# A change to a kernel

A Trainium2 kernel in Tile. Each change is traced through the code before it is run; then its result is given, and at the end why.

## The reference

~~~python
import math
import jax, jax.numpy as jnp
from jax import lax
import numpy as np
D_MODEL = 1024
BATCH = 1
SEQ = 512
DEPTH = 2
GRID_W = 64
ROPE_THETA = 10000.0
Q_BLOCK = 128
CHUNK = 128
LN_EPS = 1e-5
A_HEADS = 4
A_QK_DIM = 32
A_V_DIM = 64
A_WIDTH = A_HEADS * A_V_DIM
B_HEADS = 8
B_KV_HEADS = 2
B_HEAD_DIM = 64
B_GROUP = B_HEADS // B_KV_HEADS
B_WIDTH = B_HEADS * B_HEAD_DIM
C_GROUPS = 4
C_GROUP_DIM = 64
C_WIDTH = C_GROUPS * C_GROUP_DIM
MIX_WIDTH = A_WIDTH + B_WIDTH + C_WIDTH
A_QK_COLS = A_HEADS * 2 * A_QK_DIM
B_KV_COLS = B_KV_HEADS * B_HEAD_DIM
IN_SPLITS = (A_QK_COLS, A_QK_COLS, A_WIDTH, B_WIDTH, B_KV_COLS, B_KV_COLS, C_WIDTH, C_WIDTH)
IN_COLS = sum(IN_SPLITS)
IN_OFFSETS = tuple(int(o) for o in np.cumsum(IN_SPLITS)[:-1])
FFN_HIDDEN = -(-8 * D_MODEL // (3 * 256)) * 256
DEEPNORM_ALPHA = (2 * DEPTH) ** 0.25
DEEPNORM_BETA = (8 * DEPTH) ** -0.25
kernel_name = 'hymba_style_diffattn_gqa_axial_gmlp_deepnorm_encoder'
def layer_norm(x, g, b):
    xf = x.astype(jnp.float32)
    mu = jnp.mean(xf, axis=-1, keepdims=True)
    var = jnp.mean(jnp.square(xf - mu), axis=-1, keepdims=True)
    return ((xf - mu) * lax.rsqrt(var + LN_EPS) * g.astype(jnp.float32) + b.astype(jnp.float32)).astype(x.dtype)
def rms_norm(x, g):
    xf = x.astype(jnp.float32)
    ms = jnp.mean(jnp.square(xf), axis=-1, keepdims=True)
    return (xf * lax.rsqrt(ms + LN_EPS) * g.astype(jnp.float32)).astype(x.dtype)
def rope_cos_sin(pos, dim):
    inv = 1.0 / (ROPE_THETA ** (jnp.arange(0, dim, 2, dtype=jnp.float32) / dim))
    ang = pos.astype(jnp.float32)[:, None] * inv[None, :]
    ang = jnp.concatenate([ang, ang], axis=-1)
    return jnp.cos(ang), jnp.sin(ang)
def rotate_half(x):
    x1, x2 = jnp.split(x, 2, axis=-1)
    return jnp.concatenate([-x2, x1], axis=-1)
def apply_rope(x, cos, sin):
    shape = (cos.shape[0],) + (1,) * (x.ndim - 3) + (cos.shape[1],)
    cos = cos.reshape(shape)
    sin = sin.reshape(shape)
    return (x * cos + rotate_half(x) * sin).astype(x.dtype)
def apply_axial_rope(x, cos_r, sin_r, cos_c, sin_c):
    x_row, x_col = jnp.split(x, 2, axis=-1)
    return jnp.concatenate([apply_rope(x_row, cos_r, sin_r), apply_rope(x_col, cos_c, sin_c)], axis=-1)
def sweep_query_blocks(fn, q):
    bsz, s = q.shape[:2]
    nb = s // Q_BLOCK
    qb = jnp.moveaxis(q.reshape((bsz, nb, Q_BLOCK) + q.shape[2:]), 1, 0)
    out = lax.map(fn, qb)
    out = jnp.moveaxis(out, 0, 1)
    return out.reshape((bsz, s) + out.shape[3:])
def diff_attention(q, k, v, lam):
    scale = A_QK_DIM ** -0.5
    def block(qb):
        s = jnp.einsum('bqhcd,bkhcd->bhcqk', qb, k).astype(jnp.float32) * scale
        p = jax.nn.softmax(s, axis=-1)
        w = (p[:, :, 0] - lam * p[:, :, 1]).astype(v.dtype)
        return jnp.einsum('bhqk,bkhd->bqhd', w, v)
    return sweep_query_blocks(block, q)
def gqa_attention(q, k, v):
    scale = B_HEAD_DIM ** -0.5
    def block(qb):
        s = jnp.einsum('bqhgd,bkhd->bhgqk', qb, k).astype(jnp.float32) * scale
        p = jax.nn.softmax(s, axis=-1).astype(v.dtype)
        return jnp.einsum('bhgqk,bkhd->bqhgd', p, v)
    return sweep_query_blocks(block, q)
def chunked_spatial_gating(u, v, w_s, b_s, g, beta):
    bsz, s, _ = v.shape
    v = layer_norm(v, g, beta)
    vc = v.reshape(bsz, s // CHUNK, CHUNK, C_GROUPS, C_GROUP_DIM)
    mixed = jnp.einsum('gpq,bnqgd->bnpgd', w_s, vc) + b_s.T[None, None, :, :, None]
    return u * mixed.reshape(bsz, s, C_WIDTH)
def setup_inputs(seed: int = 0) -> dict:
    key = jax.random.key(seed)
    ks = jax.random.split(key, 20)
    nrm = jax.random.normal
    f32 = jnp.float32
    def gain(k, shape):
        return 1.0 + 0.02 * nrm(k, shape, f32)
    def bias(k, shape):
        return 0.02 * nrm(k, shape, f32)
    return {
        'x': nrm(ks[0], (BATCH, SEQ, D_MODEL), f32),
        'w_in': nrm(ks[1], (DEPTH, D_MODEL, IN_COLS), f32) * D_MODEL ** -0.5,
        'w_out': nrm(ks[2], (DEPTH, MIX_WIDTH, D_MODEL), f32) * (MIX_WIDTH ** -0.5 * DEEPNORM_BETA),
        'lam_qk': 0.1 * nrm(ks[3], (DEPTH, 4, A_QK_DIM), f32),
        'a_subln_g': gain(ks[4], (DEPTH, A_V_DIM)),
        'b_q_norm_g': gain(ks[5], (DEPTH, B_HEAD_DIM)),
        'b_k_norm_g': gain(ks[6], (DEPTH, B_HEAD_DIM)),
        'c_ln_g': gain(ks[7], (DEPTH, C_WIDTH)),
        'c_ln_b': bias(ks[8], (DEPTH, C_WIDTH)),
        'c_w_s': nrm(ks[9], (DEPTH, C_GROUPS, CHUNK, CHUNK), f32) * CHUNK ** -0.5,
        'c_b_s': gain(ks[10], (DEPTH, C_GROUPS, CHUNK)),
        'ln1_g': gain(ks[11], (DEPTH, D_MODEL)),
        'ln1_b': bias(ks[12], (DEPTH, D_MODEL)),
        'w_gate': nrm(ks[13], (DEPTH, D_MODEL, FFN_HIDDEN), f32) * D_MODEL ** -0.5,
        'w_up': nrm(ks[14], (DEPTH, D_MODEL, FFN_HIDDEN), f32) * D_MODEL ** -0.5,
        'w_down': nrm(ks[15], (DEPTH, FFN_HIDDEN, D_MODEL), f32) * (FFN_HIDDEN ** -0.5 * DEEPNORM_BETA),
        'ln2_g': gain(ks[16], (DEPTH, D_MODEL)),
        'ln2_b': bias(ks[17], (DEPTH, D_MODEL)),
    }
def reference(x, w_in, w_out, lam_qk, a_subln_g, b_q_norm_g, b_k_norm_g, c_ln_g, c_ln_b,
              c_w_s, c_b_s, ln1_g, ln1_b, w_gate, w_up, w_down, ln2_g, ln2_b):
    bsz, s, _ = x.shape
    rows = s // GRID_W
    t = jnp.arange(s, dtype=jnp.int32)
    row_id = jnp.repeat(jnp.arange(rows, dtype=jnp.int32), GRID_W)
    col_id = jnp.tile(jnp.arange(GRID_W, dtype=jnp.int32), rows)
    cos_a, sin_a = rope_cos_sin(t, A_QK_DIM)
    cos_r, sin_r = rope_cos_sin(row_id, B_HEAD_DIM // 2)
    cos_c, sin_c = rope_cos_sin(col_id, B_HEAD_DIM // 2)
    for l in range(DEPTH):
        lam_init = 0.8 - 0.6 * math.exp(-0.3 * l)
        h = jnp.einsum('bsd,de->bse', x, w_in[l])
        a_q, a_k, a_v, b_q, b_k, b_v, c_u, c_v = jnp.split(h, IN_OFFSETS, axis=-1)
        a_q = apply_rope(a_q.reshape(bsz, s, A_HEADS, 2, A_QK_DIM), cos_a, sin_a)
        a_k = apply_rope(a_k.reshape(bsz, s, A_HEADS, 2, A_QK_DIM), cos_a, sin_a)
        a_v = a_v.reshape(bsz, s, A_HEADS, A_V_DIM)
        lq = lam_qk[l].astype(jnp.float32)
        lam = jnp.exp(jnp.sum(lq[0] * lq[1])) - jnp.exp(jnp.sum(lq[2] * lq[3])) + lam_init
        a_o = diff_attention(a_q, a_k, a_v, lam)
        a_o = (rms_norm(a_o, a_subln_g[l]) * (1.0 - lam_init)).reshape(bsz, s, A_WIDTH)
        b_q = rms_norm(b_q.reshape(bsz, s, B_KV_HEADS, B_GROUP, B_HEAD_DIM), b_q_norm_g[l])
        b_q = apply_axial_rope(b_q, cos_r, sin_r, cos_c, sin_c)
        b_k = rms_norm(b_k.reshape(bsz, s, B_KV_HEADS, B_HEAD_DIM), b_k_norm_g[l])
        b_k = apply_axial_rope(b_k, cos_r, sin_r, cos_c, sin_c)
        b_v = b_v.reshape(bsz, s, B_KV_HEADS, B_HEAD_DIM)
        b_o = gqa_attention(b_q, b_k, b_v).reshape(bsz, s, B_WIDTH)
        c_o = chunked_spatial_gating(jax.nn.gelu(c_u), jax.nn.gelu(c_v),
                                     c_w_s[l], c_b_s[l], c_ln_g[l], c_ln_b[l])
        mix = jnp.einsum('bse,ed->bsd', jnp.concatenate([a_o, b_o, c_o], axis=-1), w_out[l])
        x = layer_norm(DEEPNORM_ALPHA * x + mix, ln1_g[l], ln1_b[l])
        hid = jax.nn.silu(jnp.einsum('bsd,df->bsf', x, w_gate[l])) * jnp.einsum('bsd,df->bsf', x, w_up[l])
        ffn = jnp.einsum('bsf,fd->bsd', hid, w_down[l])
        x = layer_norm(DEEPNORM_ALPHA * x + ffn, ln2_g[l], ln2_b[l])
    return x
_drawn_inputs = setup_inputs
def setup_inputs(seed=0):
    import zlib
    import numpy as np
    out = dict(_drawn_inputs(seed))
    spreads = {}
    factors = {'lam_qk': 4.083,
     'a_subln_g': 8.0,
     'b_q_norm_g': 8.0,
     'b_k_norm_g': 8.0,
     'c_ln_g': 8.0,
     'c_ln_b': 8.0,
     'c_b_s': 8.0}
    for name, (base, spread) in spreads.items():
        noise = np.random.default_rng([zlib.crc32(name.encode()), seed]).standard_normal(out[name].shape)
        drawn = base * np.exp(spread * noise) if base else spread * noise
        out[name] = __import__('jax').numpy.asarray(drawn.astype(out[name].dtype))
    for name, factor in factors.items():
        out[name] = (out[name] * factor).astype(out[name].dtype)
    return out
~~~

## The kernel

This version passes the check below.

~~~python
import math
import os
import numpy as np
import concourse.bacc as bacc
import concourse.bass as bass
import concourse.tile as tile
from concourse import mybir
from concourse.bass_utils import run_bass_kernel_spmd
from concourse.masks import make_identity
F32 = mybir.dt.float32
F32R = mybir.dt.float32r
AF = mybir.ActivationFunctionType
ALU = mybir.AluOpType
AX = mybir.AxisListType
PSUM = bass.MemoryType.PSUM
P = 128
D = 1024
T = 512
NT = T // P
DEPTH = 2
FFN = 2816
NF = FFN // P
KD = D // P
EPS = 1e-5
ALPHA = (2 * DEPTH) ** 0.25
NTAIL = 3
def r(ap):
    return ap.bitcast(F32R)
class Trunk:
    def __init__(self, nc, tc, dram, pool, psum):
        self.nc, self.tc, self.d, self.pool = nc, tc, dram, pool
        sb = lambda name, n: pool.tile([P, n], F32, name=name)
        self.X = sb("X", NT * D).rearrange("p (t d) -> p t d", t=NT)
        self.XT = sb("XT", 2 * KD * T)
        self.xT = [self.XT[:, i * KD * T:(i + 1) * KD * T].rearrange("p (k t) -> p k t", k=KD) for i in range(2)]
        self.GB = sb("GB", 2 * D)
        self.nring, self.nraw = 8, 2
        RING = sb("RING", self.nring * 1024)
        self.ring = [RING[:, i * 1024:(i + 1) * 1024] for i in range(self.nring)]
        RAW = sb("RAW", self.nraw * 1024)
        self.raw = [RAW[:, i * 1024:(i + 1) * 1024] for i in range(self.nraw)]
        self.rawi = 0
        self.ident = sb("ident", P)
        self.identr = sb("identr", P)
        self.tabs = sb("tabs", 4 * NT * 64)
        self.st = st = sb("st", 480)
        self.banks = [psum.tile([P, T], F32, name=f"bank{i}") for i in range(8)]
        make_identity(nc, self.ident)
        nc.vector.tensor_copy(out=r(self.identr), in_=self.ident)
        self.mhalf = st[:, 0:8]
        nc.vector.memset(self.mhalf, -0.5)
        tab = self.tabs.rearrange("p (a t d) -> p a t d", a=4, t=NT)
        self.cosA, self.sinA, self.cosB, self.sinB = (tab[:, i] for i in range(4))
    def region(self, tag, name, n):
        return self.pool.tile([P, n], F32, tag=tag, name=name)
    def start_layer(self, l):
        self.mixAC = self.region("r0", f"mixAC{l}", 4096).rearrange("p (h k t) -> p h k t", h=2, k=4)
        rope = self.region("r1a", f"rope{l}", 2048).rearrange("p (i t) -> p i t", i=4)
        self.t1, self.t2, self.sq = [rope[:, 0], rope[:, 1]], rope[:, 2], rope[:, 3]
        self.nat = self.region("r1b", f"nat{l}", 2048)
        self.qkA = [self.region(f"qk{i}", f"qkA{i}{l}", 4096).rearrange("p (a m t) -> p a m t", a=2, m=4) for i in range(2)]
        self.kT = self.region("kT", f"kT{l}", 2048).rearrange("p (a t) -> p a t", a=4)
        va = self.region("va", f"va{l}", 2048)
        self.V = va[:, 0:1536].rearrange("p (t d) -> p t d", t=NT)
        self.oT = va[:, 1536:2048]
        we = self.region("we", f"we{l}", 6144)
        self.E = we[:, 4096:6144]
        self.tk = [self.E[:, 256 * i:256 * (i + 1)].rearrange("p (t d) -> p t d", t=NT) for i in range(2)]
        ht = lambda off, n: we[:, off:off + n]
        self.Wall = ht(0, 4096)
        self.W = [ht(2048 * i, 2048).rearrange("p (k q) -> p k q", k=NT) for i in range(2)]
        self.uv = ht(0, 2048).rearrange("p (t d) -> p t d", t=NT)
        self.vn = ht(2048, 1024).rearrange("p (t d) -> p t d", t=NT)
        self.co = ht(3072, 1024).rearrange("p (t d) -> p t d", t=NT)
    def start_q_b(self, l):
        self.qTB = self.region("qk0", f"qTB{l}", 4096).rearrange("p (h t) -> p h t", h=8)
    def start_mix_b(self, l):
        self.mixB = [self.region(t, f"mixB{t}{l}", 2048).rearrange("p (k t) -> p k t", k=4) for t in ("r1a", "r1b")]
    def start_ffn(self, l):
        slots = []
        for tag, n in (("r0", 4096), ("r1a", 2048), ("r1b", 2048), ("qk0", 4096), ("qk1", 4096), ("kT", 2048), ("we", 6144)):
            t = self.region(tag, f"ffn{tag}{l}", n)
            slots += [t[:, i * 1024:(i + 1) * 1024] for i in range(n // 1024)]
        self.hT, self.extra = slots[:NF], slots[NF:]
        self.SG = self.region("va", f"sg{l}", 2048)
    def mix(self, kk):
        if kk < 4:
            return [self.mixAC[:, i, kk] for i in range(2)]
        return [self.mixB[i][:, kk - 4] for i in range(2)]
    def mm(self, out, lhs, rhs, start, stop):
        nc = self.nc
        lh, ll = r(lhs[0]), r(lhs[1])
        rh, rl = r(rhs[0]), r(rhs[1])
        nc.tensor.matmul(out, lh, rh, start=start, stop=False)
        nc.tensor.matmul(out, lh, rl, start=False, stop=False)
        nc.tensor.matmul(out, ll, rh, start=False, stop=stop)
    def put(self, dst, src):
        nc = self.nc
        nc.scalar.copy(out=r(dst[0]), in_=src)
        nc.vector.tensor_tensor(out=r(dst[1]), in0=src, in1=dst[0], op=ALU.subtract)
    def load(self, src, slots, raw=None):
        nc = self.nc
        hi, lo = slots
        if raw is None:
            raw = self.raw[self.rawi % self.nraw]
            self.rawi += 1
        nc.sync.dma_start(out=raw, in_=src)
        self.put([hi, lo], raw)
        return [hi, lo]
def build(nc, tc, d, ctx_pools):
    pool, psum = ctx_pools
    k = Trunk(nc, tc, d, pool, psum)
    NS = 2
    X, xT, B, st, ident = k.X, k.xT, k.banks, k.st, k.ident
    ACT, DVE, POOL, PE, SYNC = nc.scalar, nc.vector, nc.gpsimd, nc.tensor, nc.sync
    stp = [8]
    def small(n):
        if stp[0] + n > st.shape[1]:
            stp[0] = 8
        a = st[:, stp[0]:stp[0] + n]
        stp[0] += n
        return a
    def rsqrt(out, src, n):
        POOL.tensor_tensor(out=out, in0=src, in1=k.mhalf[:, 0:n], op=ALU.pow)
    order = []
    for l in range(DEPTH):
        for p in range(4):
            for i in range(4):
                order.append(("in", l, p, i))
        for i in (4, 5, 6, 7):
            order.append(("out", l, i))
        for j in range(NF):
            order.append(("gu", l, j, 0))
            order.append(("gu", l, j, 1))
        for j in range(NF):
            order.append(("dn", l, j))
    src = {}
    for key in order + [("out", l, i) for l in range(DEPTH) for i in range(4)]:
        if key[0] == "in":
            src[key] = d["w_in"][key[1], key[2], key[3]]
        elif key[0] == "out":
            src[key] = d["w_out"][key[1], key[2]]
        elif key[0] == "gu":
            src[key] = d["w_gu"][key[1], key[2], key[3]]
        else:
            src[key] = d["w_dn"][key[1], key[2]]
    free = list(k.ring)
    held = {}
    nxt = [0]
    def prefetch():
        while nxt[0] < len(order) and len(free) >= NS:
            key = order[nxt[0]]
            nxt[0] += 1
            s = [free.pop(0) for _ in range(NS)]
            held[key] = (k.load(src[key], s), s)
    def need(key):
        if key not in held:
            prefetch()
        return held[key][0]
    def done(key):
        free.extend(held.pop(key)[1])
        prefetch()
    def load_out_ac(l):
        xs = [k.XT[:, i * 1024:(i + 1) * 1024] for i in range(4 * NS)]
        for i in range(4):
            held[("out", l, i)] = (k.load(src[("out", l, i)], xs[NS * i:NS * i + NS]), [])
    def residual(tb, banks, scale):
        for n in range(2):
            xs = X[:, tb, n * T:(n + 1) * T]
            if scale is None:
                DVE.tensor_tensor(out=xs, in0=xs, in1=banks[n], op=ALU.add)
            else:
                DVE.scalar_tensor_tensor(out=xs, in0=xs, scalar=scale, in1=banks[n], op0=ALU.mult, op1=ALU.add)
    def layer_norm(tb):
        bs = small(12).rearrange("p (a c) -> p a c", a=2)
        for n in range(2):
            DVE.bn_stats(out=bs[:, n], in_=X[:, tb, n * T:(n + 1) * T])
        mv = small(2)
        DVE.bn_aggr(out=mv, in_=bs)
        ve = small(1)
        DVE.tensor_scalar_add(out=ve, in0=mv[:, 1:2], scalar1=EPS)
        rs = small(1)
        rsqrt(rs, ve, 1)
        xs = X[:, tb]
        DVE.scalar_tensor_tensor(out=xs, in0=xs, scalar=mv[:, 0:1], in1=k.GB[:, 0:D], op0=ALU.subtract, op1=ALU.mult)
        DVE.scalar_tensor_tensor(out=xs, in0=xs, scalar=rs, in1=k.GB[:, D:2 * D], op0=ALU.mult, op1=ALU.add)
    def transpose_x(tb, banks):
        for hf in range(2):
            for c in range(4):
                kk = hf * 4 + c
                PE.transpose(banks[hf][:, c * P:(c + 1) * P], X[:, tb, kk * P:(kk + 1) * P], ident)
            k.put([x[:, hf * 4:hf * 4 + 4, tb * P:(tb + 1) * P] for x in xT],
                  banks[hf].rearrange("p (c t) -> p c t", c=4))
    def load_gb(l, which):
        SYNC.dma_start(out=k.GB[:, 0:D], in_=d[f"ln{which}_g"][l:l + 1, :].broadcast_to([P, D]))
        SYNC.dma_start(out=k.GB[:, D:2 * D], in_=d[f"ln{which}_b"][l:l + 1, :].broadcast_to([P, D]))
    k.start_layer(0)
    raws = k.raw + [k.E[:, 0:1024], k.E[:, 1024:2048]]
    for c in range(KD):
        raw = k.Wall[:, c * T:(c + 1) * T]
        SYNC.dma_start(out=raw, in_=d["xT"][c])
        k.put([x[:, c] for x in xT], raw)
        if c % 2 == 0:
            i = c // 2
            key = ("in", 0, 0, i)
            s = [free.pop(0) for _ in range(NS)]
            held[key] = (k.load(src[key], s, raws[i]), s)
            nxt[0] += 1
    SYNC.dma_start(out=k.tabs, in_=d["tabs"])
    prefetch()
    for tb in range(NT):
        SYNC.dma_start(out=X[:, tb], in_=d["x"][tb * P:(tb + 1) * P, :])
    for l in range(DEPTH):
        if l > 0:
            k.start_layer(l)
        lam_init = 0.8 - 0.6 * math.exp(-0.3 * l)
        G = k.GB
        wsT = G[:, 0:512].rearrange("p (g q) -> p g q", g=4)
        clg, clb = G[:, 512:768], G[:, 768:1024]
        gq, gk, gsub = G[:, 1024:1088], G[:, 1088:1152], G[:, 1152:1216]
        lamq = G[:, 1216:1344]
        bs_ = G[:, 1344:1348]
        rt = G[:, 1408:1408 + 128].rearrange("p (a d) -> p a d", a=2)
        SYNC.dma_start(out=wsT, in_=d["c_w_sT"][l])
        SYNC.dma_start(out=clg, in_=d["c_ln_g"][l:l + 1, :].broadcast_to([P, 256]))
        SYNC.dma_start(out=clb, in_=d["c_ln_b"][l:l + 1, :].broadcast_to([P, 256]))
        SYNC.dma_start(out=gq, in_=d["b_q_norm_g"][l:l + 1, :].broadcast_to([P, 64]))
        SYNC.dma_start(out=gk, in_=d["b_k_norm_g"][l:l + 1, :].broadcast_to([P, 64]))
        SYNC.dma_start(out=gsub, in_=d["a_subln_g"][l:l + 1, :].broadcast_to([P, 64]))
        SYNC.dma_start(out=lamq, in_=d["lam_qk"][l:l + 1, :].broadcast_to([P, 128]))
        SYNC.dma_start(out=bs_, in_=d["c_b_sT"][l])
        def in_proj(p, banks, outer_tb, evac):
            keys = [("in", l, p, i) for i in range(4)]
            def w(kk):
                return [a[:, (kk % 2) * T:(kk % 2 + 1) * T] for a in need(keys[kk // 2])]
            def x_(kk, tb):
                return [a[:, kk, tb * P:(tb + 1) * P] for a in xT]
            if outer_tb:
                for tb in range(NT):
                    bk = B[banks[tb % len(banks)]]
                    for kk in range(KD):
                        k.mm(bk, x_(kk, tb), w(kk), kk == 0, kk == KD - 1)
                        if tb == NT - 1 and kk % 2 == 1:
                            done(keys[kk // 2])
                    evac(tb, bk)
            else:
                for kk in range(KD):
                    for tb in range(NT):
                        k.mm(B[banks[tb]], x_(kk, tb), w(kk), kk == 0, kk == KD - 1)
                    if kk % 2 == 1:
                        done(keys[kk // 2])
                for tb in range(NT):
                    evac(tb, B[banks[tb]])
        def evac_c(tb, bk):
            uv = k.uv[:, tb]
            ACT.activation(out=uv, in_=bk, func=AF.Gelu_apprx_tanh)
            v = uv[:, 256:512]
            bs = small(6)
            DVE.bn_stats(out=bs, in_=v)
            mv = small(2)
            DVE.bn_aggr(out=mv, in_=bs)
            ve = small(1)
            DVE.tensor_scalar_add(out=ve, in0=mv[:, 1:2], scalar1=EPS)
            rs = small(1)
            rsqrt(rs, ve, 1)
            DVE.scalar_tensor_tensor(out=v, in0=v, scalar=mv[:, 0:1], in1=clg, op0=ALU.subtract, op1=ALU.mult)
            DVE.scalar_tensor_tensor(out=k.vn[:, tb], in0=v, scalar=rs, in1=clb, op0=ALU.mult, op1=ALU.add)
        in_proj(0, [0, 1, 2, 5], l > 0, evac_c)
        pr = small(64)
        lq4 = lamq.rearrange("p (a b c) -> p a b c", a=2, b=2)
        DVE.tensor_tensor(out=pr.rearrange("p (a c) -> p a c", a=2), in0=lq4[:, :, 0], in1=lq4[:, :, 1], op=ALU.mult)
        sm = small(2)
        DVE.tensor_reduce(out=sm, in_=pr.rearrange("p (a c) -> p a c", a=2), op=ALU.add, axis=AX.X)
        tri = [0]
        def rbank():
            b = B[(3, 4, 5, 6, 7)[tri[0] % 5]]
            tri[0] += 1
            return b
        evi = [0]
        def move(out, src):
            evi[0] += 1
            if evi[0] % 2:
                ACT.copy(out=out, in_=src)
            else:
                DVE.tensor_copy(out=out, in_=src)
        def split(hi, lo, src):
            ACT.copy(out=r(hi), in_=src)
            DVE.tensor_tensor(out=r(lo), in0=src, in1=hi, op=ALU.subtract)
        def turn(out, src):
            PE.matmul(out, r(src), r(k.identr), start=True, stop=True)
        def evac_a(tb, bk):
            t1, t2 = k.t1[tb % 2], k.t2
            v4 = lambda t: t.rearrange("p (a m c) -> p a m c", a=2, m=8)
            v5 = lambda t: t.rearrange("p (a m h c) -> p a m h c", a=2, m=8, h=2)
            ca = k.cosA[:, tb].rearrange("p (a c) -> p a c", a=2).unsqueeze(2).broadcast_to([P, 2, 8, 32])
            sa = k.sinA[:, tb].rearrange("p (a h c) -> p a h c", a=2, h=2)
            DVE.tensor_tensor(out=v4(t1), in0=v4(bk), in1=ca, op=ALU.mult)
            for h in range(2):
                s_ = sa[:, :, h].unsqueeze(2).broadcast_to([P, 2, 8, 16])
                DVE.tensor_tensor(out=v5(t2)[:, :, :, h], in0=v5(bk)[:, :, :, 1 - h], in1=s_, op=ALU.mult)
            POOL.tensor_tensor(out=t1, in0=t1, in1=t2, op=ALU.add)
            nq = k.nat[:, 0:1024].rearrange("p (m e s c) -> p m e s c", m=8, e=2, s=2)
            nk = k.nat[:, 1024:2048].rearrange("p (m s e c) -> p m s e c", m=8, s=2, e=2)
            for a, hi, lo in ((0, nq[:, :, :, 0], nq[:, :, :, 1]), (1, nk[:, :, 0], nk[:, :, 1])):
                split(hi, lo, v4(t1)[:, a].unsqueeze(2).broadcast_to([P, 8, 2, 32]))
            for a in range(2):
                for i in range(2):
                    tbk = rbank()
                    for c in range(4):
                        o = (8 * a + 4 * i + c) * P
                        turn(tbk[:, c * P:(c + 1) * P], k.nat[:, o:o + P])
                    move(r(k.qkA[i][:, a, :, tb * P:(tb + 1) * P]), tbk.rearrange("p (c t) -> p c t", c=4))
        in_proj(1, [0, 1], True, evac_a)
        for g2 in range(2):
            mb = B[2]
            for gg in range(2):
                g = g2 * 2 + gg
                PE.matmul(mb[:, gg * 256:(gg + 1) * 256].rearrange("p (n d) -> p n d", n=NT),
                          wsT[:, g], k.vn[:, :, g * 64:(g + 1) * 64], start=True, stop=True)
                DVE.scalar_tensor_tensor(
                    out=k.co[:, :, g * 64:(g + 1) * 64],
                    in0=mb[:, gg * 256:(gg + 1) * 256].rearrange("p (n d) -> p n d", n=NT),
                    scalar=bs_[:, g:g + 1], in1=k.uv[:, :, g * 64:(g + 1) * 64], op0=ALU.add, op1=ALU.mult)
            tbk = rbank()
            for tb in range(NT):
                PE.transpose(tbk[:, tb * P:(tb + 1) * P], k.co[:, tb, g2 * P:(g2 + 1) * P], ident)
            k.put(k.mix(2 + g2), tbk)
        def rope_b(tb, src, nh, t1, t2, sq, cosg, sing):
            n = nh * 64
            t1, t2, sq = t1[:, 0:n], t2[:, 0:n], sq[:, 0:n]
            hd = lambda t: t.rearrange("p (h d) -> p h d", h=nh)
            ax = lambda t: t.rearrange("p (h a e c) -> p h a e c", h=nh, a=2, e=2)
            ACT.activation(out=sq, in_=src, func=AF.Square)
            ms = small(nh)
            DVE.tensor_reduce(out=ms, in_=hd(sq), op=ALU.add, axis=AX.X)
            me = small(nh)
            DVE.tensor_scalar(out=me, in0=ms, scalar1=1.0 / 64, scalar2=EPS, op0=ALU.mult, op1=ALU.add)
            rs = small(nh)
            rsqrt(rs, me, nh)
            DVE.tensor_tensor(out=hd(t1), in0=hd(src), in1=cosg.unsqueeze(1).broadcast_to([P, nh, 64]), op=ALU.mult)
            sg = sing.rearrange("p (a e c) -> p a e c", a=2, e=2)
            for e in range(2):
                DVE.tensor_tensor(out=ax(t2)[:, :, :, e], in0=ax(src)[:, :, :, 1 - e],
                                  in1=sg[:, :, e].unsqueeze(1).broadcast_to([P, nh, 2, 16]), op=ALU.mult)
            POOL.tensor_tensor(out=t1, in0=t1, in1=t2, op=ALU.add)
            DVE.tensor_tensor(out=hd(t1), in0=hd(t1), in1=rs.unsqueeze(2).broadcast_to([P, nh, 64]), op=ALU.mult)
            return t1
        def gain_tabs(g, scale, dst_c, dst_s):
            gv = g.rearrange("p (a e c) -> p a e c", a=2, e=2)
            rg = rt[:, 0]
            rv = rg.rearrange("p (a e c) -> p a e c", a=2, e=2)
            for e in range(2):
                POOL.tensor_scalar_mul(out=rv[:, :, e], in0=gv[:, :, 1 - e], scalar1=scale)
            gs = rt[:, 1]
            POOL.tensor_scalar_mul(out=gs, in0=g, scalar1=scale)
            POOL.tensor_tensor(out=dst_c, in0=k.cosB, in1=gs.unsqueeze(1).broadcast_to([P, NT, 64]), op=ALU.mult)
            POOL.tensor_tensor(out=dst_s, in0=k.sinB, in1=rg.unsqueeze(1).broadcast_to([P, NT, 64]), op=ALU.mult)
        tq = [G[:, 1536 + 256 * i:1536 + 256 * (i + 1)].rearrange("p (t d) -> p t d", t=NT) for i in range(2)]
        tk = k.tk
        gain_tabs(gk, 1.0, tk[0], tk[1])
        gain_tabs(gq, 64 ** -0.5, tq[0], tq[1])
        def evac_b(tb, bk):
            ACT.copy(out=k.V[:, tb], in_=bk[:, 0:384])
            t = rope_b(tb, bk[:, 384:512], 2, k.t1[tb % 2], k.t2, k.sq, tk[0][:, tb], tk[1][:, tb])
            n = k.nat[:, (tb % 2) * 512:(tb % 2) * 512 + 512]
            nk = n.rearrange("p (j s e d) -> p j s e d", j=2, s=2, e=2)
            split(nk[:, :, 0], nk[:, :, 1], t.rearrange("p (j d) -> p j d", j=2).unsqueeze(2).broadcast_to([P, 2, 2, 64]))
            tbk = rbank()
            for c in range(4):
                turn(tbk[:, c * P:(c + 1) * P], n[:, c * P:(c + 1) * P])
            move(r(k.kT[:, :, tb * P:(tb + 1) * P]), tbk.rearrange("p (c t) -> p c t", c=4))
        in_proj(2, [0, 1], True, evac_b)
        le = small(2)
        ACT.activation(out=le, in_=sm, func=AF.Exp)
        nl = small(1)
        DVE.scalar_tensor_tensor(out=nl, in0=le[:, 1:2], scalar=-lam_init, in1=le[:, 0:1], op0=ALU.add, op1=ALU.subtract)
        gs1 = small(64)
        DVE.tensor_scalar_mul(out=gs1, in0=gsub, scalar1=1.0 - lam_init)
        Sb = [5, 6, 7]
        sbi = [0]
        def sbank():
            b = B[Sb[sbi[0] % 3]]
            sbi[0] += 1
            return b
        tbi = [0]
        def tbank():
            b = B[3 + tbi[0] % 2]
            tbi[0] += 1
            return b
        E = k.E
        ei = 0
        for hp in range(2):
            qk = k.qkA[hp]
            s0s = small(8)
            s0v = s0s.rearrange("p (t h) -> p t h", t=NT)
            for qb in range(NT):
                for hh in range(2):
                    e = [E[:, (2 * (ei % 2) + m) * T:(2 * (ei % 2) + m + 1) * T] for m in range(2)]
                    ei += 1
                    ss = [s0v[:, qb, hh:hh + 1], small(1)]
                    for m in range(2):
                        S = sbank()
                        PE.matmul(S, r(qk[:, 0, 2 * hh + m, qb * P:(qb + 1) * P]), r(qk[:, 1, 2 * hh + m]), start=True, stop=True)
                        nm = small(1)
                        DVE.tensor_reduce(out=nm, in_=S, op=ALU.max, axis=AX.X, negate=True)
                        ACT.activation(out=e[m], in_=S, func=AF.Exp, bias=nm, accum_out=ss[m])
                    r1 = small(1)
                    DVE.reciprocal(out=r1, in_=ss[1])
                    c = small(1)
                    DVE.scalar_tensor_tensor(out=c, in0=ss[0], scalar=nl, in1=r1, op0=ALU.mult, op1=ALU.mult)
                    DVE.scalar_tensor_tensor(out=e[0], in0=e[1], scalar=c, in1=e[0], op0=ALU.mult, op1=ALU.add)
                    tbk = tbank()
                    for kb in range(NT):
                        PE.transpose(tbk[:, kb * P:(kb + 1) * P], e[0][:, kb * P:(kb + 1) * P], ident)
                    ACT.copy(out=k.W[hh][:, :, qb * P:(qb + 1) * P], in_=tbk.rearrange("p (k q) -> p k q", k=NT))
            r0 = small(8)
            DVE.reciprocal(out=r0, in_=s0s)
            pv = B[2]
            for kb in range(NT):
                for hh in range(2):
                    h = 2 * hp + hh
                    PE.matmul(pv[64 * hh:64 * hh + 64, :], k.V[:, kb, h * 64:(h + 1) * 64], k.W[hh][:, kb],
                              start=kb == 0, stop=kb == NT - 1)
            oT = k.oT
            ACT.copy(out=oT, in_=pv)
            tbk = tbank()
            for tb in range(NT):
                PE.transpose(tbk[:, tb * P:(tb + 1) * P], oT[:, tb * P:(tb + 1) * P], ident)
            v3 = lambda t: t.rearrange("p (a d) -> p a d", a=8)
            bc = lambda t: t.unsqueeze(2).broadcast_to([P, 8, 64])
            DVE.tensor_tensor(out=v3(oT), in0=v3(tbk), in1=bc(r0), op=ALU.mult)
            ACT.activation(out=tbk, in_=oT, func=AF.Square)
            ms = small(8)
            DVE.tensor_reduce(out=ms, in_=v3(tbk), op=ALU.add, axis=AX.X)
            me = small(8)
            DVE.tensor_scalar(out=me, in0=ms, scalar1=1.0 / 64, scalar2=EPS, op0=ALU.mult, op1=ALU.add)
            rs = small(8)
            rsqrt(rs, me, 8)
            DVE.tensor_tensor(out=v3(oT), in0=v3(oT), in1=bc(rs), op=ALU.mult)
            DVE.tensor_tensor(out=v3(oT), in0=v3(oT), in1=gs1.unsqueeze(1).broadcast_to([P, 8, 64]), op=ALU.mult)
            tbk = tbank()
            for tb in range(NT):
                PE.transpose(tbk[:, tb * P:(tb + 1) * P], oT[:, tb * P:(tb + 1) * P], ident)
            k.put(k.mix(hp), tbk)
        k.start_q_b(l)
        def evac_q(tb, bk):
            t = rope_b(tb, bk, 8, k.t1[tb % 2], k.t2, k.sq, tq[0][:, tb], tq[1][:, tb])
            n = k.nat[:, (tb % 2) * 1024:(tb % 2) * 1024 + 1024]
            nq = n.rearrange("p (h s d) -> p h s d", h=8, s=2)
            split(nq[:, :, 0], nq[:, :, 1], t.rearrange("p (h d) -> p h d", h=8))
            for i in range(2):
                tbk = tbank()
                for c in range(4):
                    turn(tbk[:, c * P:(c + 1) * P], n[:, (4 * i + c) * P:(4 * i + c + 1) * P])
                move(r(k.qTB[:, 4 * i:4 * i + 4, tb * P:(tb + 1) * P]), tbk.rearrange("p (c t) -> p c t", c=4))
        in_proj(3, [0, 1], True, evac_q)
        load_out_ac(l)
        k.start_mix_b(l)
        load_gb(l, 1)
        def attn_b(qb):
            pv = B[2]
            for j in range(2):
                wT = k.W[j].rearrange("p k (c q) -> p k c q", c=4)
                for c in range(4):
                    S = sbank()
                    for i in range(2):
                        PE.matmul(S, r(k.qTB[:, 2 * c + j, qb * P:(qb + 1) * P]), r(k.kT[:, 2 * j + i]), start=i == 0, stop=i == 1)
                    nm = small(1)
                    DVE.tensor_reduce(out=nm, in_=S, op=ALU.max, axis=AX.X, negate=True)
                    p_ = E[:, c * T:(c + 1) * T]
                    s_ = small(1)
                    ACT.activation(out=p_, in_=S, func=AF.Exp, bias=nm, accum_out=s_)
                    rs = small(1)
                    DVE.reciprocal(out=rs, in_=s_)
                    DVE.tensor_scalar_mul(out=p_, in0=p_, scalar1=rs)
                    tbk = tbank()
                    for kb in range(NT):
                        PE.transpose(tbk[:, kb * P:(kb + 1) * P], p_[:, kb * P:(kb + 1) * P], ident)
                    ACT.copy(out=wT[:, :, c], in_=tbk.rearrange("p (k q) -> p k q", k=NT))
            for kb in range(NT):
                for j in range(2):
                    PE.matmul(pv[64 * j:64 * j + 64, :], k.V[:, kb, 256 + j * 64:256 + (j + 1) * 64], k.W[j][:, kb],
                              start=kb == 0, stop=kb == NT - 1)
            k.put([m[:, :, qb * P:(qb + 1) * P] for m in k.mixB], pv.rearrange("p (c q) -> p c q", c=4))
        def w_out(tb, ks, scale, last):
            for n in range(2):
                for kk in ks:
                    w = need(("out", l, kk))
                    k.mm(B[n], [m[:, tb * P:(tb + 1) * P] for m in k.mix(kk)], [a[:, n * T:(n + 1) * T] for a in w],
                         kk == ks[0], kk == ks[-1])
            residual(tb, [B[0], B[1]], scale)
            if last:
                for kk in ks:
                    done(("out", l, kk))
        AC, BB = (0, 1, 2, 3), (4, 5, 6, 7)
        def finish1(tb):
            w_out(tb, BB, None, tb == NT - 1)
            layer_norm(tb)
            transpose_x(tb, [B[3], B[4]])
        attn_b(0)
        w_out(0, AC, ALPHA, False)
        w_out(1, AC, ALPHA, False)
        attn_b(1)
        w_out(2, AC, ALPHA, False)
        w_out(3, AC, ALPHA, True)
        attn_b(2)
        finish1(0)
        attn_b(3)
        finish1(1)
        finish1(2)
        finish1(3)
        load_gb(l, 2)
        k.start_ffn(l)
        hT = k.hT
        pairs = [(0, 1), (5, 6), (2, 7), (3, 4)]
        def gate_up(j, bk, toks):
            for a in range(2):
                w = need(("gu", l, j, a))
                for kk in range(KD):
                    k.mm(B[bk[a]][:, toks], [q[:, kk * P:(kk + 1) * P] for q in w], [x[:, kk, toks] for x in xT],
                         kk == 0, kk == KD - 1)
        def hidden(j, bk):
            sg = k.SG[:, (j % 2) * T:(j % 2 + 1) * T]
            ACT.activation(out=sg, in_=B[bk[0]], func=AF.Silu)
            DVE.tensor_tensor(out=sg, in0=sg, in1=B[bk[1]], op=ALU.mult)
            k.put([hT[j][:, 0:T], hT[j][:, T:2 * T]], sg)
        early = slice(0, 3 * P)
        late = slice(3 * P, T)
        for j in range(2):
            gate_up(j, pairs[j % 4], early)
        for j in range(2):
            gate_up(j, pairs[j % 4], late)
            done(("gu", l, j, 0))
            done(("gu", l, j, 1))
            hidden(j, pairs[j % 4])
        for j in range(2, NF):
            gate_up(j, pairs[j % 4], slice(0, T))
            done(("gu", l, j, 0))
            done(("gu", l, j, 1))
            hidden(j, pairs[j % 4])
        dbank = [[2, 7], [3, 4], [0, 1], [5, 6]]
        first = [pairs[(NF - 4) % 4], pairs[(NF - 3) % 4], pairs[(NF - 2) % 4], pairs[(NF - 1) % 4]]
        dbank = [list(p) for p in first]
        def down(j, tb, n):
            w = need(("dn", l, j))
            hp = [hT[j][:, i * T + tb * P:i * T + (tb + 1) * P] for i in range(NS)]
            k.mm(B[dbank[tb][n]], hp, [a[:, n * T:(n + 1) * T] for a in w], j == 0, j == NF - 1)
        for j in range(NF - NTAIL):
            for tb in range(NT):
                for n in range(2):
                    down(j, tb, n)
            done(("dn", l, j))
        for tb in range(NT):
            for n in range(2):
                for j in range(NF - NTAIL, NF):
                    down(j, tb, n)
            if tb == NT - 1:
                for j in range(NF - NTAIL, NF):
                    done(("dn", l, j))
            bk = [B[dbank[tb][0]], B[dbank[tb][1]]]
            residual(tb, bk, ALPHA)
            layer_norm(tb)
            if l == DEPTH - 1:
                SYNC.dma_start(out=d["out"][tb * P:(tb + 1) * P, :], in_=X[:, tb])
            else:
                transpose_x(tb, bk)
def rope_tables():
    def cs(pos, dim):
        inv = (1.0 / (np.float32(10000.0) ** (np.arange(0, dim, 2, dtype=np.float32) / np.float32(dim)))).astype(np.float32)
        ang = pos.astype(np.float32)[:, None] * inv[None, :]
        ang = np.concatenate([ang, ang], axis=-1)
        sgn = np.concatenate([-np.ones(dim // 2, np.float32), np.ones(dim // 2, np.float32)])
        return np.cos(ang).astype(np.float32), (np.sin(ang) * sgn).astype(np.float32)
    t = np.arange(T)
    ca, sa = cs(t, 32)
    cr, sr = cs(t // 64, 32)
    cc, sc = cs(t % 64, 32)
    s = np.float32(32 ** -0.5)
    tabs = [np.concatenate([ca * s, ca], 1), np.concatenate([sa * s, sa], 1),
            np.concatenate([cr, cc], 1), np.concatenate([sr, sc], 1)]
    a = np.stack(tabs).reshape(4, NT, P, 64)
    return np.ascontiguousarray(a.transpose(2, 0, 1, 3).reshape(P, 4 * NT * 64).astype(np.float32))
def lay_out(i):
    c = np.ascontiguousarray
    x = np.asarray(i["x"])[0]
    L = DEPTH
    w = np.asarray(i["w_in"])
    bq = w[:, :, 768:1280].reshape(L, D, 2, 4, 64).transpose(0, 1, 3, 2, 4).reshape(L, D, 512)
    panels = [w[:, :, 1536:2048], w[:, :, 0:512],
              np.concatenate([w[:, :, 512:768], w[:, :, 1408:1536], w[:, :, 1280:1408]], 2), bq]
    w_in = np.stack(panels, 1).reshape(L, 4, 4, 2, P, T).transpose(0, 1, 2, 4, 3, 5).reshape(L, 4, 4, P, 1024)
    wo = np.asarray(i["w_out"])
    wb = wo[:, 256:768].reshape(L, 2, 4, 64, D).transpose(0, 2, 1, 3, 4).reshape(L, 512, D)
    w_out = np.concatenate([wo[:, 0:256], wo[:, 768:1024], wb], 1).reshape(L, KD, P, D)
    gu = np.stack([np.asarray(i["w_gate"]), np.asarray(i["w_up"])], 1)
    w_gu = gu.reshape(L, 2, KD, P, NF, P).transpose(0, 4, 1, 3, 2, 5).reshape(L, NF, 2, P, 1024)
    w_dn = np.asarray(i["w_down"]).reshape(L, NF, P, D)
    f = lambda n: np.asarray(i[n])
    return {
        "x": c(x), "xT": c(x.T.reshape(KD, P, T)), "w_in": c(w_in), "w_out": c(w_out), "w_gu": c(w_gu), "w_dn": c(w_dn),
        "tabs": rope_tables(), "lam_qk": c(f("lam_qk").reshape(L, 128)), "a_subln_g": c(f("a_subln_g")),
        "b_q_norm_g": c(f("b_q_norm_g")), "b_k_norm_g": c(f("b_k_norm_g")), "c_ln_g": c(f("c_ln_g")),
        "c_ln_b": c(f("c_ln_b")), "c_w_sT": c(f("c_w_s").transpose(0, 3, 1, 2)), "c_b_sT": c(f("c_b_s").transpose(0, 2, 1)),
        "ln1_g": c(f("ln1_g")), "ln1_b": c(f("ln1_b")), "ln2_g": c(f("ln2_g")), "ln2_b": c(f("ln2_b")),
    }
def kernel(**inputs):
    arrays = lay_out(inputs)
    nc = bacc.Bacc("TRN2", target_bir_lowering=False, num_devices=1)
    d = {n: nc.dram_tensor(n, a.shape, mybir.dt.from_np(a.dtype), kind="ExternalInput").ap() for n, a in arrays.items()}
    d["out"] = nc.dram_tensor("out", (T, D), F32, kind="ExternalOutput").ap()
    with tile.TileContext(nc) as tc:
        with tc.tile_pool(name="sb", bufs=1) as pool, tc.tile_pool(name="ps", bufs=1, space=PSUM) as psum:
            build(nc, tc, d, (pool, psum))
    res = run_bass_kernel_spmd(nc, [arrays], core_ids=[0])
    return res.results[0]["out"].reshape(1, T, D)
~~~

## The check

Each version is built for the chip and then run in the instruction-level simulator with its race detector on. The run must end, and the outputs must be finite and agree with the reference within bounds. A version can fail by a data race, a semaphore race, a deadlock, NaN or inf, wrong values, a read of memory that it has not written, or a refusal by the build. The simulator fills memory that was never written with NaN and refuses most reads of bytes that still belong to an earlier tile. Tile gives a tile its slot at its first write; tiles of one tag take their slots in the order in which the code first writes them, while other ready work may be reordered; a deadlock over slots is found when the kernel is built.

## Change 1, to the kernel above

~~~diff
--- before.py
+++ after.py
@@ -23,7 +23,7 @@
 KD = D // P
 EPS = 1e-5
 ALPHA = (2 * DEPTH) ** 0.25
-NTAIL = 3
+NTAIL = 5
 def r(ap):
     return ap.bitcast(F32R)
 class Trunk:
@@ -147,23 +147,28 @@
     free = list(k.ring)
     held = {}
     nxt = [0]
+    spare = []
     def prefetch():
-        while nxt[0] < len(order) and len(free) >= NS:
+        while nxt[0] < len(order):
             key = order[nxt[0]]
+            pool_ = spare if key[0] == "dn" and len(spare) >= NS else free
+            if len(pool_) < NS:
+                break
             nxt[0] += 1
-            s = [free.pop(0) for _ in range(NS)]
-            held[key] = (k.load(src[key], s), s)
+            s = [pool_.pop(0) for _ in range(NS)]
+            held[key] = (k.load(src[key], s), s, pool_)
     def need(key):
         if key not in held:
             prefetch()
         return held[key][0]
     def done(key):
-        free.extend(held.pop(key)[1])
+        _, s, pool_ = held.pop(key)
+        pool_.extend(s)
         prefetch()
     def load_out_ac(l):
         xs = [k.XT[:, i * 1024:(i + 1) * 1024] for i in range(4 * NS)]
         for i in range(4):
-            held[("out", l, i)] = (k.load(src[("out", l, i)], xs[NS * i:NS * i + NS]), [])
+            held[("out", l, i)] = (k.load(src[("out", l, i)], xs[NS * i:NS * i + NS]), [], free)
     def residual(tb, banks, scale):
         for n in range(2):
             xs = X[:, tb, n * T:(n + 1) * T]
@@ -204,7 +209,7 @@
             i = c // 2
             key = ("in", 0, 0, i)
             s = [free.pop(0) for _ in range(NS)]
-            held[key] = (k.load(src[key], s, raws[i]), s)
+            held[key] = (k.load(src[key], s, raws[i]), s, free)
             nxt[0] += 1
     SYNC.dma_start(out=k.tabs, in_=d["tabs"])
     prefetch()
@@ -273,7 +278,7 @@
         DVE.tensor_reduce(out=sm, in_=pr.rearrange("p (a c) -> p a c", a=2), op=ALU.add, axis=AX.X)
         tri = [0]
         def rbank():
-            b = B[(3, 4, 5, 6, 7)[tri[0] % 5]]
+            b = B[(3, 4, 5, 6)[tri[0] % 4]]
             tri[0] += 1
             return b
         evi = [0]
@@ -309,8 +314,8 @@
                     for c in range(4):
                         o = (8 * a + 4 * i + c) * P
                         turn(tbk[:, c * P:(c + 1) * P], k.nat[:, o:o + P])
-                    move(r(k.qkA[i][:, a, :, tb * P:(tb + 1) * P]), tbk.rearrange("p (c t) -> p c t", c=4))
-        in_proj(1, [0, 1], True, evac_a)
+                    ACT.copy(out=r(k.qkA[i][:, a, :, tb * P:(tb + 1) * P]), in_=tbk.rearrange("p (c t) -> p c t", c=4))
+        in_proj(1, [0, 1, 2, 7], True, evac_a)
         for g2 in range(2):
             mb = B[2]
             for gg in range(2):
@@ -369,7 +374,6 @@
             for c in range(4):
                 turn(tbk[:, c * P:(c + 1) * P], n[:, c * P:(c + 1) * P])
             move(r(k.kT[:, :, tb * P:(tb + 1) * P]), tbk.rearrange("p (c t) -> p c t", c=4))
-        in_proj(2, [0, 1], True, evac_b)
         le = small(2)
         ACT.activation(out=le, in_=sm, func=AF.Exp)
         nl = small(1)
@@ -388,15 +392,16 @@
             tbi[0] += 1
             return b
         E = k.E
-        ei = 0
-        for hp in range(2):
+        ei = [0]
+        r0 = [None, None]
+        def attn_a(hp):
             qk = k.qkA[hp]
             s0s = small(8)
             s0v = s0s.rearrange("p (t h) -> p t h", t=NT)
             for qb in range(NT):
                 for hh in range(2):
-                    e = [E[:, (2 * (ei % 2) + m) * T:(2 * (ei % 2) + m + 1) * T] for m in range(2)]
-                    ei += 1
+                    e = [E[:, (2 * (ei[0] % 2) + m) * T:(2 * (ei[0] % 2) + m + 1) * T] for m in range(2)]
+                    ei[0] += 1
                     ss = [s0v[:, qb, hh:hh + 1], small(1)]
                     for m in range(2):
                         S = sbank()
@@ -413,8 +418,9 @@
                     for kb in range(NT):
                         PE.transpose(tbk[:, kb * P:(kb + 1) * P], e[0][:, kb * P:(kb + 1) * P], ident)
                     ACT.copy(out=k.W[hh][:, :, qb * P:(qb + 1) * P], in_=tbk.rearrange("p (k q) -> p k q", k=NT))
-            r0 = small(8)
-            DVE.reciprocal(out=r0, in_=s0s)
+            r0[hp] = small(8)
+            DVE.reciprocal(out=r0[hp], in_=s0s)
+        def attn_a_out(hp):
             pv = B[2]
             for kb in range(NT):
                 for hh in range(2):
@@ -428,7 +434,7 @@
                 PE.transpose(tbk[:, tb * P:(tb + 1) * P], oT[:, tb * P:(tb + 1) * P], ident)
             v3 = lambda t: t.rearrange("p (a d) -> p a d", a=8)
             bc = lambda t: t.unsqueeze(2).broadcast_to([P, 8, 64])
-            DVE.tensor_tensor(out=v3(oT), in0=v3(tbk), in1=bc(r0), op=ALU.mult)
+            DVE.tensor_tensor(out=v3(oT), in0=v3(tbk), in1=bc(r0[hp]), op=ALU.mult)
             ACT.activation(out=tbk, in_=oT, func=AF.Square)
             ms = small(8)
             DVE.tensor_reduce(out=ms, in_=v3(tbk), op=ALU.add, axis=AX.X)
@@ -442,6 +448,11 @@
             for tb in range(NT):
                 PE.transpose(tbk[:, tb * P:(tb + 1) * P], oT[:, tb * P:(tb + 1) * P], ident)
             k.put(k.mix(hp), tbk)
+        attn_a(0)
+        in_proj(2, [0, 1], True, evac_b)
+        attn_a_out(0)
+        attn_a(1)
+        attn_a_out(1)
         k.start_q_b(l)
         def evac_q(tb, bk):
             t = rope_b(tb, bk, 8, k.t1[tb % 2], k.t2, k.sq, tq[0][:, tb], tq[1][:, tb])
@@ -512,6 +523,7 @@
         load_gb(l, 2)
         k.start_ffn(l)
         hT = k.hT
+        spare.extend(k.extra)
         pairs = [(0, 1), (5, 6), (2, 7), (3, 4)]
         def gate_up(j, bk, toks):
             for a in range(2):
@@ -549,6 +561,7 @@
             for tb in range(NT):
                 for n in range(2):
                     down(j, tb, n)
+            spare.append(hT[j])
             done(("dn", l, j))
         for tb in range(NT):
             for n in range(2):
@@ -557,6 +570,7 @@
             if tb == NT - 1:
                 for j in range(NF - NTAIL, NF):
                     done(("dn", l, j))
+                spare.clear()
             bk = [B[dbank[tb][0]], B[dbank[tb][1]]]
             residual(tb, bk, ALPHA)
             layer_norm(tb)
~~~

### Trace

1. The hunks, in order.
   - `NTAIL = 5`: the last five down-projection panels are kept for the per-token tail.
   - `spare`, `prefetch`, `done`, `held`: a second slot pool, used by `dn` keys only; `held` entries become triples.
   - `load_out_ac` and the first-layer loads: a third element `free` is added.
   - `rbank`: banks 3, 4, 5, 6, with 7 removed.
   - `evac_a`: the copy is always on ACT, and `in_proj(1)` uses banks 0, 1, 2, 7.
   - `in_proj(2, [0, 1], True, evac_b)` is deleted from its old place.
   - The `hp` loop is cut into `attn_a` and `attn_a_out`, with `ei` and `r0` as lists.
   - New sequence: `attn_a(0)`, `in_proj(2)`, `attn_a_out(0)`, `attn_a(1)`, `attn_a_out(1)`.
   - `spare.extend(k.extra)`, `spare.append(hT[j])`, `spare.clear()`.

2. Slot count. The regions of `start_ffn` give 4+2+2+4+4+2+6 = 24 slots of 1024. `hT` takes 22, so `k.extra` is slots 22 and 23, columns 4096:6144 of the `we` tile. That is one pair. The ring has 8 slots, four pairs. Can the tail's five panels, j = 17..21, all be held at once? Ring four plus spare one is already five, and `hT[0..16]` add eight more pairs by the end of the j loop. The need is met.

3. Is a recycled `hT[j]` still being read when it is refilled? `spare.append(hT[j])` follows all eight `down(j, tb, n)` calls, the only readers of that slot. The refill is a later write of the same tile, so Tile orders it after those matmuls. At j = 0 spare may hold the odd slot `hT[0]`, and `len(spare) >= NS` prevents a half pair from being popped. Each key returns its slots to the pool it came from, so `free` gets all eight ring slots back.

4. Can spare slots leak into the next layer? After the last `dn` key the order continues with `("in", 1, ...)`, and `key[0] == "dn"` is false there, so those loads take ring slots. `spare.clear()` runs after the five `done` calls, when no `dn` key is held. The next layer's `start_layer` tiles then wait for the release of the ffn tiles, whose last readers are the tail matmuls. No panel load ahead of those matmuls needs a later tile, so no wait cycle appears.

5. PSUM banks. `in_proj(1)` puts tb = 0..3 in B[0], B[1], B[2], B[7]. `rbank` now avoids 7, so no transpose output lands in an accumulating bank. B[2] is next used by `mb` and B[7] by `sbank`, both later accesses to the same tiles and hence ordered. The PSUM page of the Trainium skill makes same-bank access by two engines an error, and Tile serialises it within a tile. The ACT copy out of `tbk` into an SBUF fp32r view has the same form as the odd branch of `move`. This closes.

6. Scratch columns of `st`. `small` wraps in 8..480, so 472 columns. From `le` to the end of `attn_a_out(1)`: 2+1+64 = 67. Each `attn_a` takes 8 + 8·5 + 8 = 56, so 112 for two. Each `attn_a_out` takes 24, so 48. `in_proj(2)` takes 4·(2+2+2) = 24. The sum is 251, below 472. `nl`, `gs1` and `r0[0]` are not overwritten while live, apart from the wrap's unused tail, which cannot make up the difference.

7. The moved projection. What does `in_proj(2)` read? Its weights come from the ring and `xT` is unchanged until `load_out_ac`. `evac_b` writes `k.V`, `k.nat` and `k.kT`. `attn_a(0)` reads only `qkA[0]`, `ident`, `nl` and E, and writes E and `k.W`. `k.V` is first read in `attn_a_out(0)`, after `in_proj(2)`. So V is written before its first reader.

8. `evac_b` also reads tables: `rope_b(tb, bk[:, 384:512], 2, ..., tk[0][:, tb], tk[1][:, tb])`. Where are they? `tk = k.tk`, and `self.tk = [self.E[:, 256 * i:256 * (i + 1)]... for i in range(2)]`. Thus `tk[0]` is E[:, 0:256] and `tk[1]` is E[:, 256:512]. They are written once per layer by `gain_tabs(gk, 1.0, tk[0], tk[1])`, which stays before `attn_a(0)`; the diff does not touch that line or the definition of `tk`.

9. Does `attn_a(0)` write E[:, 0:512]? With `ei[0]` = 0, `e[0]` = E[:, 0:512] and `e[1]` = E[:, 512:1024]. `ACT.activation(out=e[m], in_=S, func=AF.Exp, ...)` with m = 0 overwrites all 512 columns, that is both tables. At ei = 1, e is E[:, 1024:2048]. A middle trip, ei = 4, writes 0:1024 again. The last trip, ei = 7, writes 1024:2048, so 0:512 holds trip 6: qb = 3, hh = 0, after `DVE.scalar_tensor_tensor(out=e[0], in0=e[1], scalar=c, in1=e[0], ...)`.

10. Could the scheduler run `evac_b` before the overwrite? Its reads come after the Exp writes in traced order, so they depend on them, and Tile keeps that order. The Exp writes likewise wait for the Pool writes of `gain_tabs`. No race arises, and the bytes are written and belong to the live `we` tile. On every schedule `evac_b` multiplies by unnormalised attention weights in place of gain·cos and gain·sin.

11. Effect. `DVE.tensor_tensor(out=hd(t1), in0=hd(src), in1=cosg...)` then yields a `b_k` with no rotation, with gains replaced by differences of exponentials. `split` and `turn` put it in `k.kT`, which every score of `attn_b` reads. The table values are finite: e[0] is at most 1 and c is a finite quotient, since each sum is at least about 1. Scores get their row maximum subtracted, so the softmax is finite too. The eight B heads make half of `mix`, and the result passes through `layer_norm` to the output in both layers. The original gains are scaled by 8, so the true scores are sharp and the substituted ones differ grossly.

12. Remaining place: `tq` lies in G[:, 1536:2048], outside E, and survives until `evac_q`; `load_gb(l, 1)` comes after that. It closes.

13. Forecast: the spare pool, the banks and the scratch columns hold. The `tk` tables sharing E[:, 0:512] with the first exponentials of `attn_a(0)` are destroyed before `evac_b` reads them, on every schedule and with ordered, written bytes. The run should end with finite but wrong outputs.

Verdict before the run: it gives wrong values (chance of passing: 3 in 100).

### Result

The version gave wrong values.

~~~text
output 0 (1, 512, 1024): relative error 2.401e-01 (under 2e-2 is asked for); farthest at (0, 119, 241): -0.3326118588447571 for 0.8431463837623596
~~~

## Trying a fix

Steps 8 to 11 found it: the first Exp of attn_a(0) covers tk[0] and tk[1] in E[:, 0:512] before the moved in_proj(2). Corrupted b_k in k.kT gives output 0 its finite relative error 2.401e-01 against 2e-2. The tables need columns that survive attn_a(0).

~~~diff
--- before.py
+++ after.py
@@ -66,5 +66,4 @@
         we = self.region("we", f"we{l}", 6144)
         self.E = we[:, 4096:6144]
-        self.tk = [self.E[:, 256 * i:256 * (i + 1)].rearrange("p (t d) -> p t d", t=NT) for i in range(2)]
         ht = lambda off, n: we[:, off:off + n]
         self.Wall = ht(0, 4096)
@@ -362,5 +361,5 @@
             POOL.tensor_tensor(out=dst_s, in0=k.sinB, in1=rg.unsqueeze(1).broadcast_to([P, NT, 64]), op=ALU.mult)
         tq = [G[:, 1536 + 256 * i:1536 + 256 * (i + 1)].rearrange("p (t d) -> p t d", t=NT) for i in range(2)]
-        tk = k.tk
+        tk = [G[:, 512 + 256 * i:512 + 256 * (i + 1)].rearrange("p (t d) -> p t d", t=NT) for i in range(2)]
         gain_tabs(gk, 1.0, tk[0], tk[1])
         gain_tabs(gq, 64 ** -0.5, tq[0], tq[1])
~~~

G[:, 512:1024] holds clg and clb, last read by evac_c in in_proj(0); gain_tabs comes later and Tile orders its writes after those reads. Nothing writes the columns again until load_gb(l, 1), after evac_b. The tables fill exactly 512 columns, clear of gq, gk, gsub, rt and tq. No tile is added. The main remaining risk is a smaller numerical fault hidden by the wrong keys; the banks, scratch columns and spare slots were traced clean. Chance of passing: 93 in 100.

The patched version passed the check.

The run confirms that the key tables in E were the only fault the check met; the patched version was not run on a chip. The patch cures it: the tables now survive `attn_a(0)`. It gives up no part of the change, but the Pool table writes now wait for `evac_c`'s reads of `clg` and `clb`. Tracing `gain_tabs(gk, 1.0, tk[0], tk[1])` between `attn_a(0)` and `in_proj(2)` would be another place to mend.

## Why change 1 failed

The rule, from the code, is that two views of one tile that overlap share those bytes and the last ordered write wins. In the kernel above the change, `in_proj(2, [0, 1], True, evac_b)` stood before the `hp` loop, so `rope_b` read the tables before any Exp reached E. That placement was the protection. A chip following the same dependencies would compute the same wrong keys; that is not run.

The trace in hindsight. Steps 8 to 10 decided it: the tables' place in E, the trips that overwrite it, and the ordering that makes the damage certain. The recount of step 6 agrees.

Step 7 is false in "reads only `qkA[0]`, `ident`, `nl` and E": `attn_a(0)` also reads the PSUM score and transpose banks and its own `small` statistics. This does not alter the finding. Step 3 is false in "the only readers of that slot": `put`, called in `hidden`, also reads hT[j][:, 0:T] as `in1=dst[0]`. Step 4 is too wide in "whose last readers are the tail matmuls": the `SG` tile is last read by `put` in the last `hidden`, and the tiles of `r1a` and `r1b` are last read by `down` matmuls of the main j loop. All these reads are traced before the tail, so the conclusions of the two steps stand.

The first result confirms finite values. The patched version keeps the spare pool, the banks and the moved projection, which supports the conclusions of steps 2 to 6 in the simulator.

To carry over. When a block is moved past another, list every scratch view that the moved block reads, resolve each to its columns in the parent tile, and check that the block now ahead of it writes none of them between the write that the moved block means to read and that read. Check in the same way the moved block's writes against what the other block reads.
